# A change to a kernel

A Trainium2 kernel in Tile. Each change is traced through the code before it is run; then its result is given, and at the end why.

## The inputs

From the reference program:

~~~python
D_MODEL = 1024
BATCH = 1
SEQ = 512
DEPTH = 1
A_HEADS = 8
A_GROUPS = 2
A_HPG = A_HEADS // A_GROUPS
HEAD_DIM = 64
A_WIDTH = A_HEADS * HEAD_DIM
KV_WIDTH = A_GROUPS * HEAD_DIM
CMP_BLOCK = 32
CMP_STRIDE = 16
CMP_HIDDEN = 128
SLC_BLOCK = 64
SLC_TOP_N = 16
WINDOW = 512
Q_BLOCK = 128
ROPE_THETA = 10000.0
FORCE_SCORE = 1e30
B_HEADS = 4
B_KDIM = 128
B_VDIM = 128
B_FWIDTH = B_HEADS * B_KDIM
B_WIDTH = B_HEADS * B_VDIM
CHUNK = 64
NORM_EPS = 1e-5
IN_SPLITS = (A_WIDTH,
             6 * KV_WIDTH,
             A_HEADS * 3,
             A_WIDTH,
             B_FWIDTH,
             B_FWIDTH,
             B_WIDTH,
             B_WIDTH,
             D_MODEL,
             D_MODEL)
IN_WIDTH = sum(IN_SPLITS)
SPLIT_POINTS = tuple(int(v) for v in np.cumsum(IN_SPLITS)[:-1])
kernel_name = "nsa_hgrn2_gated_parallel_deepnorm"
_drawn_inputs = setup_inputs
def setup_inputs(seed: int = 0) -> dict:
    key = jax.random.key(seed)
    ks = jax.random.split(key, 20)
    beta = (8 * DEPTH) ** -0.25
    nrm = lambda k, shape, s: jax.random.normal(k, shape, jnp.float32) * s
    return {
        "x": nrm(ks[0], (BATCH, SEQ, D_MODEL), 1.0),
        "w_in": nrm(ks[1], (DEPTH, D_MODEL, IN_WIDTH), D_MODEL ** -0.5),
        "b_in": nrm(ks[2], (DEPTH, IN_WIDTH), 0.01),
        "pe_cmp_k": nrm(ks[3], (DEPTH, CMP_BLOCK, HEAD_DIM), 0.1),
        "w_cmp_k1": nrm(ks[4], (DEPTH, CMP_BLOCK * HEAD_DIM, CMP_HIDDEN), (CMP_BLOCK * HEAD_DIM) ** -0.5),
        "w_cmp_k2": nrm(ks[5], (DEPTH, CMP_HIDDEN, HEAD_DIM), CMP_HIDDEN ** -0.5),
        "pe_cmp_v": nrm(ks[6], (DEPTH, CMP_BLOCK, HEAD_DIM), 0.1),
        "w_cmp_v1": nrm(ks[7], (DEPTH, CMP_BLOCK * HEAD_DIM, CMP_HIDDEN), (CMP_BLOCK * HEAD_DIM) ** -0.5),
        "w_cmp_v2": nrm(ks[8], (DEPTH, CMP_HIDDEN, HEAD_DIM), CMP_HIDDEN ** -0.5),
        "hgrn_lb_logits": nrm(ks[9], (DEPTH + 1, B_FWIDTH), 0.1),
        "hgrn_norm_g": 1.0 + nrm(ks[10], (DEPTH, B_WIDTH), 0.01),
        "w_branch_a": nrm(ks[11], (DEPTH, A_WIDTH, D_MODEL), beta * A_WIDTH ** -0.5),
        "w_branch_b": nrm(ks[12], (DEPTH, B_WIDTH, D_MODEL), beta * B_WIDTH ** -0.5),
        "w_out": nrm(ks[13], (DEPTH, D_MODEL, D_MODEL), beta * D_MODEL ** -0.5),
        "ln_g": 1.0 + nrm(ks[14], (DEPTH, D_MODEL), 0.01),
        "ln_b": nrm(ks[15], (DEPTH, D_MODEL), 0.01),
    }
def setup_inputs(seed=0):
    import zlib
    import numpy as np
    out = dict(_drawn_inputs(seed))
    spreads = {}
    factors = {'b_in': 8.0,
     'pe_cmp_k': 8.0,
     'w_cmp_k1': 8.0,
     'w_cmp_k2': 8.0,
     'pe_cmp_v': 8.0,
     'w_cmp_v1': 5.123,
     'w_cmp_v2': 4.009,
     'hgrn_lb_logits': 8.0,
     'hgrn_norm_g': 8.0,
     'w_branch_a': 2.974,
     'ln_g': 5.75,
     'ln_b': 5.727}
    for name, (base, spread) in spreads.items():
        noise = np.random.default_rng([zlib.crc32(name.encode()), seed]).standard_normal(out[name].shape)
        drawn = base * np.exp(spread * noise) if base else spread * noise
        out[name] = __import__('jax').numpy.asarray(drawn.astype(out[name].dtype))
    for name, factor in factors.items():
        out[name] = (out[name] * factor).astype(out[name].dtype)
    return out
~~~

## The kernel

This version passes the check below. Parts that the changes do not touch are left out, as marked.

~~~python
from contextlib import ExitStack
import numpy as np
import concourse.bass as bass
import concourse.tile as tile
from concourse import mybir
from concourse._compat import with_exitstack
F32 = mybir.dt.float32
F32R = mybir.dt.float32r
I32 = mybir.dt.int32
AF = mybir.ActivationFunctionType
ALU = mybir.AluOpType
AX = mybir.AxisListType
S = 512
DM = 1024
P = 128
KT = DM // P
# ... lines 17 to 23 stand in the diff
    0, 512, 1280, 1304, 1816, 2328, 2840, 3352, 3864, 4888)
C_END = 5912
_COLS = {"kcmp": C_KV, "vcmp": C_KV + 128, "kslc": C_KV + 256, "v0": C_KV + 384,
         "kwin": C_KV + 512, "v1": C_KV + 640}
# ... lines 28 to 34 stand in the diff
NB = 4 + len(M_TILES)
NV, PV = 256 + 24, 320
BRANCH = [("b", 0), ("b", 2), ("b", 4), ("a", 0), ("a", 2), ("b", 6), ("a", 4), ("a", 6)]
def _columns(name):
# ... lines 39 to 42 left out
O_LB = NB
O_NG = O_LB + 8
O_PEK = O_NG + 4
O_PEV = O_PEK + 16
# ... lines 47 to 57 stand in the diff
        for run in list(self.runs):
            if run[1] <= self.now:
                wait = next(run[0], None)
                if wait is None:
                    self.runs.remove(run)
                else:
                    run[1] = self.now + wait
        for work in self.late:
# ... lines 66 to 71 stand in the diff
@with_exitstack
def layer_kernel(ctx: ExitStack, tc: tile.TileContext, xT, xn, w0, wi, wf, wv, small, brow, consts,
                 w1, w2, wbr, wout, lng, lnb, out):
    nc = tc.nc
    V, A, G = nc.vector, nc.scalar, nc.gpsimd
    class T:
        @staticmethod
        def matmul(*a, **k):
            return tc.keep_in_program_order(nc.tensor.matmul(*a, **k))
        @staticmethod
        def transpose(*a, **k):
            return tc.keep_in_program_order(nc.tensor.transpose(*a, **k))
    def dma(o, i):
# ... lines 85 to 92 stand in the diff
    pst = ctx.enter_context(tc.tile_pool(name="pst", bufs=2, space=bass.MemoryType.PSUM))
    pso = ctx.enter_context(tc.tile_pool(name="pso", bufs=2, space=bass.MemoryType.PSUM))
# ... lines 95 to 101 stand in the diff
        return pa.tile([P, 512], F32, name="pa", tag="pa")
    def PS():
        return pss.tile([P, 512], F32, name="pss", tag="pss")
    def PT():
        return pst.tile([P, 512], F32, name="pst", tag="pst")
    def PO():
        return pso.tile([P, 512], F32, name="pso", tag="pso")
    def dma_act(o, i):
        tc.keep_in_program_order(A.dma_start(o, i))
    def act_set(name):
        return tc.keep_in_program_order(A.preload_act_table_set(name)).ins
    def split2(src, dst_hi, dst_lo):
        A.copy(dst_hi, src)
        V.tensor_tensor(dst_lo, src, dst_hi.bitcast(F32), ALU.subtract)
    first = T2(), T2()
    halves = slice(0, 256), slice(256, 512)
    for n in halves:
        dma(first[0][:, n], xT[:, 0, n])
        dma_act(first[1][:, n], w0[0][:, n])
# ... lines 121 to 123 left out
    warm = PO()
    for _ in range(7):
        T.matmul(warm[:, 0:128], zero, zero, start=True, stop=True)
    sml = cst.tile([P, O_END], F32, name="sml")
    con = cst.tile([P, K_SM], F32, name="con")
    xh, xl = [], []
    fps = [PO(), PO(), PS(), PS()]
    for kt in range(KT):
        xr, wr = first if kt == 0 else (T2(), T2())
        if kt:
            dma(xr, xT[:, kt])
            dma(wr, w0[kt])
        if kt == 4:
            dma(sml, small)
        h, l, wh, wl = T2(dt=F32R), T2(dt=F32R), T2(dt=F32R), T2(dt=F32R)
        xh.append(h)
        xl.append(l)
        if kt == 0:
            for n in halves:
                A.copy(h[:, n], xr[:, n])
                tc.keep_in_program_order(V.tensor_copy(wh[:, n], wr[:, n]))
                tc.keep_in_program_order(V.tensor_tensor(l[:, n], xr[:, n], h[:, n].bitcast(F32), ALU.subtract))
                tc.keep_in_program_order(V.tensor_tensor(wl[:, n], wr[:, n], wh[:, n].bitcast(F32), ALU.subtract))
            for i, j in ((0, 0), (1, 0), (0, 1), (1, 1)):
                for a, b in ((wh, h), (wh, l), (wl, h)):
                    for m in (2 * j, 2 * j + 1):
                        T.matmul(fps[m][:, halves[i]], a[:, 128 * m:128 * m + 128], b[:, halves[i]],
                                 start=i == 0 and a is wh and b is h, stop=False)
# ... lines 152 to 161 left out
    raws, parts = {}, {}
    def load(i):
        if i < len(order) and i not in raws:
            raws[i] = strm.tile([P, 1024], F32, name="wraw", tag="wraw")
            dma(raws[i], wf[i] if i < len(M_TILES) else wbr[i - len(M_TILES)])
    def split(i):
        if i < len(order) and i not in parts:
            hi = strm.tile([P, 1024], F32R, name="whi", tag="whi")
            lo = strm.tile([P, 1024], F32R, name="wlo", tag="wlo")
            split2(raws[i], hi, lo)
            parts[i] = hi, lo
    for i in range(3):
        load(i)
    smask, cosT, sinT, amask = [T2() for _ in range(4)]
    dma(con, consts[:, 0:K_SM])
    for i, t in enumerate((smask, cosT, sinT, amask)):
        dma(t, consts[:, K_SM + 512 * i:K_SM + 512 * i + 512])
    ident = con[:, K_ID:K_ID + 128]
# ... lines 180 to 184 left out
    ones = cst.tile([P, 32], F32, name="ones")
    G.memset(ones, 1.0 / 128.0)
    hbias = cst.tile([P, NB], F32, name="hbias")
    epst = cst.tile([P, 1], F32, name="epst")
    G.memset(epst, EPS)
    V.tensor_scalar(hbias, sml[:, 0:NB], 0.5, None, ALU.mult)
    attn_sb = [T2() for _ in range(4)]
    for t in attn_sb:
        G.memset(t, 0.0)
    kcB = cst.tile([P, 32], F32, name="kcB")
    vv = cst.tile([P, 4, 2, 256], F32R, name="vv")
    asum = cst.tile([P, 4, 512], F32, name="asum")
    vcB = cst.tile([P, 128], F32, name="vcB")
    split(0)
    sig_f = []
    for m in range(4):
        s = T2()
        A.activation(s, fps[m], AF.Sigmoid, bias=bias(m))
        sig_f.append(s)
    split(1)
    weave = _Weave()
    def proj(name):
        i = M_INDEX[name]
        load(i + 3)
        split(i + 2)
        hi, lo = parts[i]
        ps = PA()
        for kt in range(KT):
            if kt % 2 == 0:
                weave.tick()
            c = slice(128 * kt, 128 * kt + 128)
# ... lines 216 to 274 stand in the diff
        ps = PA()
        for kt in range(KT):
            if kt % 2 == 0:
                weave.tick()
            T.matmul(ps, xh[kt][:, c], wis[kt][0], start=kt == 0, stop=False)
            T.matmul(ps, xh[kt][:, c], wis[kt][1], start=False, stop=False)
            T.matmul(ps, xl[kt][:, c], wis[kt][0], start=False, stop=kt == KT - 1)
        v = T2()
        tc.keep_in_program_order(V.tensor_tensor(v, ps, bri, ALU.add))
        vi.append(v)
    vtail = []
    def split_vtail():
        for k in range(2):
            raw, hi, lo = T2(NV), T2(NV, F32R), T2(NV, F32R)
            dma(raw, wv[k])
            split2(raw, hi, lo)
            vtail.append((hi, lo))
    def proj_v():
        i = M_INDEX["v0"]
        load(i + 3)
        split(i + 2)
        load(i + 4)
        for tt in range(4):
            c = slice(128 * tt, 128 * tt + 128)
            ps = PA()
            for kt in range(KT):
                if kt % 4 == 0:
                    weave.tick()
                if kt < 6:
                    n = slice(PV * (kt % 3), PV * (kt % 3) + NV)
                    hi, lo = (t[:, n] for t in parts[i + kt // 3])
                else:
                    hi, lo = vtail[kt - 6]
                T.matmul(ps[:, 0:NV], xh[kt][:, c], hi, start=kt == 0, stop=False)
                T.matmul(ps[:, 0:NV], xh[kt][:, c], lo, start=False, stop=False)
                T.matmul(ps[:, 0:NV], xl[kt][:, c], hi, start=False, stop=kt == KT - 1)
            v = T2(NV)
            tc.keep_in_program_order(V.tensor_tensor(v, ps[:, 0:NV], brv, ALU.add))
            vd = vv[:, tt].rearrange("p b (g c) -> p b g c", c=64)
            v4 = v[:, 0:256].rearrange("p (b g c) -> p b g c", b=2, c=64)
            split2(v4, vd[:, :, 0:4:3], vd[:, :, 1:3])
            G.tensor_copy(gat[:, tt], v[:, 256:NV])
            vts.append(vv[:, tt])
        gates()
        split(i + 3)
    def silu_tile(name):
        ps, m = proj(name)
        s, dst = T2(), T2()
        A.activation(s, ps, AF.Sigmoid, bias=bias(m))
# ... lines 324 to 326 left out
        ps, m = proj(name)
        r = T2()
        A.activation(r, ps, AF.Identity, bias=bias(m))
# ... lines 330 to 333 left out
        ps = PT()
# ... lines 335 to 354 left out
    def hgrn(h):
# ... lines 356 to 365 left out
        eb, e1, e2 = T2(), T2(), T2()
# ... lines 367 to 388 left out
        ps = transpose4(e2, 3)
# ... lines 390 to 394 left out
        at = attn_sb[h]
# ... lines 396 to 405 left out
        st = T2()
# ... lines 407 to 424 left out
    def hgrn_norm():
        while len(osq) < 4:
            yield 1
        yield D["n0"]
        pm = PS()
# ... lines 430 to 432 left out
        V.tensor_scalar(rs, pm, EPS, None, ALU.add)
        yield D["n1"]
# ... lines 435 to 438 left out
        exps.append(act_set("exp_and_others"))
        rms = []
        for h in range(4):
            rms.append(T2())
            for b in range(4):
                dma(rms[h][32 * b:32 * b + 32], rs[32 * h:32 * h + 32])
            yield 3
        yield D["n2"] - 9
        for h in range(4):
            while "zb%d" % h not in zs:
                yield 1
            o = osq[h][0]
            G.tensor_tensor(o, o, rms[h], ALU.mult)
# ... lines 452 to 454 left out
            split2(o, *ob[h])
            yield 1
    def cmp_hidden(a, de):
        tt = T2()
        for g in range(2):
            for r in range(2):
                dma(tt[64 * r:64 * r + 64, 256 * g:256 * g + 256],
# ... lines 462 to 464 left out
        for t in mvv:
            G.memset(t[:, :, :, 31], 0.0)
        yield D["c0"]
        pe = sml[:, (O_PEK, O_PEV)[a]:(O_PEK, O_PEV)[a] + 16]
        ttv = tt.rearrange("p (g n e) -> p g n e", g=2, e=8)
        for jh in range(2):
            V.tensor_tensor(mvv[jh][:, :, :, 0:31], ttv[:, :, jh:jh + 31].rearrange("p g n e -> p e g n"),
                            pe[:, 8 * jh:8 * jh + 8].unsqueeze(2).unsqueeze(3).to_broadcast([P, 8, 2, 31]),
                            ALU.add)
        mvs[a] = mv
    mvs, ready = [None, None], set()
    def cmp_kv():
# ... lines 477 to 482 stand in the diff
                T.matmul(hp[64 * a:64 * a + 64, 0:128], mvs[a][j // 8][:, 64 * (j % 8):64 * (j % 8) + 64],
                         w1s[a][j // 4][:, 128 * (j % 4):128 * (j % 4) + 128], start=j == 0, stop=j == 15)
            if j == 7:
                yield 1
        he, hs = T2(128), T2(128)
        A.activation(he, hp[:, 0:128], AF.Exp, scale=-1.0)
        V.tensor_scalar(he, he, 1.0, None, ALU.add)
# ... lines 490 to 495 stand in the diff
        V.tensor_copy(hT[:, 0:64], ps[:, 0:64])
# ... lines 497 to 502 stand in the diff
            T.matmul(ps[:, 64 + 64 * g:128 + 64 * g], hT[:, 64 + 128 * g:192 + 128 * g], w2s[:, 128:192],
                     start=False, stop=g == 1)
        for g in range(2):
            V.tensor_copy(kcB[64 * g:64 * g + 64], ps[64 * g:64 * g + 64, 32 * g:32 * g + 32])
        A.copy(vcB, ps[:, 64:192])
        ready.add("cmp")
    gat = cst.tile([P, 4, 24], F32, name="gat")
    gv = gat.rearrange("p i (h b) -> p i h b", b=3)
    def gates():
        gflat = gat.rearrange("p i c -> p (i c)")
        A.activation(gflat, gflat, AF.Exp, scale=-1.0)
        V.tensor_scalar(gflat, gflat, 1.0, 2.0, ALU.add, ALU.mult)
        V.reciprocal(gflat, gflat)
        V.tensor_tensor(gv[:, :, :, 0], gv[:, :, :, 0], rvalid.unsqueeze(2).to_broadcast([P, 4, 8]), ALU.mult)
        ready.add("gates")
    def rope(raw):
        rot, r = T2(), T2()
        for b in range(4):
            dma(rot[32 * b:32 * b + 32], raw[32 * (b ^ 1):32 * (b ^ 1) + 32])
        V.tensor_tensor(r, raw, cosT, ALU.mult)
        return r, rot
    KH = cst.tile([P, 2, 512], F32R, name="kh")
    KL = cst.tile([P, 2, 512], F32R, name="kl")
    def keys(br, raw):
        r, rot = rope(raw)
        yield D["r0"]
        V.tensor_tensor(rot, rot, sinT, ALU.mult)
        V.tensor_tensor(r, r, rot, ALU.add)
        split2(r, KH[:, br], KL[:, br])
        ready.add("keys%d" % br)
    QAB = {}
    def queries(m, q):
        r, rot = rope(q)
        yield D["r0"]
        V.tensor_tensor(rot, rot, sinT, ALU.mult)
        V.tensor_tensor(r, r, rot, ALU.add)
        QAB[m] = T2(dt=F32R), T2(dt=F32R)
# ... lines 540 to 547 stand in the diff
                gs = slice(64 * g, 64 * g + 64)
                T.matmul(pg[g][32 * m:32 * m + 32], kcB[gs], qraw[m][gs], start=True, stop=True)
        sT = T2(), T2()
        A.copy(sT[0], pg[0])
        V.tensor_copy(sT[1], pg[1])
        yield D["p2"]
# ... lines 554 to 559 stand in the diff
        V.tensor_tensor(s.rearrange("p (i m n) -> p i m n", i=4, n=32),
                        ps.rearrange("p (i m n) -> p i m n", i=4, n=32),
                        cmask.unsqueeze(2).to_broadcast([P, 4, 4, 32]), ALU.add)
        mx = SM(16, "mx")
        V.tensor_reduce(mx, s3, AX.X, ALU.max)
        V.tensor_tensor(s3, s3, mx.unsqueeze(2).to_broadcast([P, 16, 32]), ALU.subtract)
        A.activation(s, s, AF.Exp, scale=0.125)
        yield D["p0"]
        while "gates" not in ready:
            yield 1
        V.tensor_reduce(mx, s3, AX.X, ALU.add)
        V.reciprocal(mx, mx)
        mxm = mx.rearrange("p (i m) -> p i m", i=4)
# ... lines 573 to 649 stand in the diff
                rows = slice(32 * m, 32 * m + 32)
# ... lines 651 to 747 stand in the diff
                yield 1
            r = asum[:, m]
            V.tensor_tensor(r, r, zs["za%d" % m], ALU.mult)
            oa[m] = T2(dt=F32R), T2(dt=F32R)
            split2(r, *oa[m])
            yield 1
    oa = [None] * 4
    vi, vts, wis = [], [], []
    bri, brv = T2(), T2(NV)
# ... lines 757 to 772 stand in the diff
            dma(w1s[a][j], w1[a, :, 512 * j:512 * j + 512])
    nat = act_set("natural_log_exp_and_others")
    with tc.issue_after(nat):
        lower_bounds()
        for h in range(4):
            k, lf = T2(), T2()
            fg = sig_f[h]
            V.tensor_scalar(fg, fg, oml[:, h:h + 1], lb[:, h:h + 1], ALU.mult, ALU.add)
            V.tensor_scalar(k, fg, -1.0, 1.0, ALU.mult, ALU.add)
            A.activation(lf, fg, AF.Ln)
            klf[h] = k, lf
    exps.append(act_set("exp_and_others"))
    def cmp_tile(a, name):
        ps, m = proj(name)
# ... lines 787 to 789 left out
        weave.start(cmp_hidden(a, de))
    qraw = []
    def q_tile(m):
        qraw.append(evac("q%d" % m))
        weave.start(queries(m, qraw[m]))
    for t in range(4):
        weave.start(hgrn(t), D["h0"])
        proj_i(t)
    for name in SEQ:
        if name[1:] == "cmp":
            cmp_tile("kv".index(name[0]), name)
            if name[0] == "v":
                weave.start(cmp_kv())
            continue
        if name[0] == "k":
            weave.start(keys(int(name == "kwin"), evac(name)))
            continue
        if name[0] == "q":
            m = int(name[1])
            if m == 0:
                split_vtail()
            q_tile(m)
            if m == 1:
# ... lines 813 to 825 stand in the diff
            A.activation(t, ps, AF.Tanh, bias=hbias[:, m:m + 1], scale=0.5)
        V.scalar_tensor_tensor(z, t, 1.0, z, ALU.add, ALU.mult)
        zs[name] = z
    wo, woraw = [], {}
    def load_out(kt):
        if 0 <= kt < 8:
            woraw[kt] = [T2(), T2()]
            for hf in range(2):
                dma(woraw[kt][hf], wout[kt, :, 512 * hf:512 * hf + 512])
    def minus_mean(src, scale=1.0):
        s = SM(2, "rsum")
        for hf in range(2):
            A.activation(src[hf], src[hf], AF.Identity, scale=scale, accum_out=s[:, hf:hf + 1])
        nm = SM(1, "nm")
        V.tensor_scalar(nm, s[:, 0:1], s[:, 1:2], -1.0 / DM, ALU.add, ALU.mult)
        return nm
# ... lines 842 to 844 left out
    def split_out(kt):
        hl = [(T2(dt=F32R), T2(dt=F32R)) for _ in range(2)]
        nm = wmean[kt]
        for raw, (hi, lo) in zip(woraw[kt], hl):
            A.activation(hi, raw, AF.Identity, bias=nm)
            V.scalar_tensor_tensor(lo, raw, nm, hi.bitcast(F32), ALU.add, ALU.subtract)
        wo.append(hl)
# ... lines 852 to 855 left out
            split_out(n)
        if 0 <= n + 1 < 8:
            mean_out(n + 1)
    gm = {}
# ... lines 860 to 866 stand in the diff
            out_ahead(2 * i + "ab".index(c) - 16)
    y, rb = [], {}
    lg, lbn = [T2(), T2()], [T2(), T2()]
    for n, (mix, m0) in enumerate(BRANCH):
        i = len(M_TILES) + n
        load(i + 3)
        split(i + 2)
        hi, lo = parts[i]
        if mix == "a" and m0 == 0:
            weave.drain()
        for m in (m0, m0 + 1):
            ps = (PA, PS)[m % 2]()
            for kt in range(4):
                if kt % 2 == 0:
                    weave.tick()
                o4 = (oa if mix == "a" else ob)[kt]
                c = slice(512 * (m - m0) + 128 * kt, 512 * (m - m0) + 128 * kt + 128)
                T.matmul(ps, hi[:, c], o4[0], start=kt == 0, stop=False)
                T.matmul(ps, hi[:, c], o4[1], start=False, stop=False)
                T.matmul(ps, lo[:, c], o4[0], start=False, stop=kt == 3)
            r = T2()
            V.scalar_tensor_tensor(r, gm["g%s%d" % (mix, m)], 1.0, ps, ALU.add, ALU.mult)
            if mix == "b":
                rb[m] = r
            else:
                V.tensor_tensor(r, r, rb[m], ALU.add)
                hl = T2(dt=F32R), T2(dt=F32R)
                split2(r, *hl)
                y.append(hl)
        out_ahead(n)
    for hf in range(2):
        n = slice(512 * hf, 512 * hf + 512)
# ... lines 899 to 905 stand in the diff
        nm = minus_mean(res[tt], ALPHA)
        for hf in range(2):
            A.activation(res[tt][hf], res[tt][hf], AF.Identity, bias=nm)
    eye, r2h, r2l = T2(128, F32R), T2(256, F32R), T2(256, F32R)
    rlast = res[3][1][:, 256:512]
    V.tensor_copy(eye, ident)
    A.activation(r2h, rlast, AF.Identity, scale=2.0)
    V.scalar_tensor_tensor(r2l, rlast, 2.0, r2h.bitcast(F32), ALU.mult, ALU.subtract)
    def outputs(ps, tt, hf, a, b):
        c = slice(128 * tt, 128 * tt + 128)
        for kt in range(8):
            hi, lo = wo[kt][hf]
            T.matmul(ps, y[kt][0][:, c], hi[:, a:b], start=kt == 0, stop=False)
            T.matmul(ps, y[kt][0][:, c], lo[:, a:b], start=False, stop=False)
            T.matmul(ps, y[kt][1][:, c], hi[:, a:b], start=False, stop=kt == 7)
            yield kt
    for tt in range(3):
        bst = SM(12, "bst")
        xr = res[tt]
        bank = (PT, PO, PA)[tt]
        pso_ = bank(), bank()
        runs = [outputs(pso_[hf], tt, hf, 0, 512) for hf in range(2)]
        if tt == 0:
            for _ in zip(*runs):
                pass
        for hf in range(2):
            for _ in runs[hf]:
                pass
            V.scalar_tensor_tensor(xr[hf], pso_[hf], 0.5, xr[hf], ALU.mult, ALU.add)
            V.bn_stats(bst[:, 6 * hf:6 * hf + 6], xr[hf])
            V.tensor_tensor(xr[hf], xr[hf], lg[hf], ALU.mult)
        ag = SM(2, "ag")
        V.bn_aggr(ag, bst[:, 0:12])
        rs = SM(1, "rs")
        with tc.issue_after(nat):
            A.activation(rs, ag[:, 1:2], AF.Sqrt, bias=epst)
        V.reciprocal(rs, rs)
        for hf in range(2):
            V.scalar_tensor_tensor(xr[hf], xr[hf], rs[:, 0:1], lbn[hf], ALU.mult, ALU.add)
            dma(out[128 * tt:128 * tt + 128, 512 * hf:512 * hf + 512], xr[hf])
    xr, ss, junk = res[3], SM(4, "ss"), T2()
    for u, (hf, a, b) in enumerate(((0, 0, 512), (1, 0, 256))):
        ps = PS()[:, 0:b - a]
        for _ in outputs(ps, 3, hf, a, b):
            pass
        V.scalar_tensor_tensor(xr[hf][:, a:b], ps, 0.5, xr[hf][:, a:b], ALU.mult, ALU.add)
        A.activation(junk[:, 0:b - a], xr[hf][:, a:b], AF.Square, accum_out=ss[:, u:u + 1])
        V.tensor_tensor(xr[hf][:, a:b], xr[hf][:, a:b], lg[hf][:, a:b], ALU.mult)
    V.tensor_scalar(ss[:, 0:1], ss[:, 0:1], 1.0 / DM, EPS, ALU.mult, ALU.add)
    V.scalar_tensor_tensor(ss[:, 1:2], ss[:, 1:2], 1.0 / DM, ss[:, 0:1], ALU.mult, ALU.add)
    ps = PT()[:, 0:256]
    run = outputs(ps, 3, 1, 256, 512)
    next(run)
    T.matmul(ps, eye, r2h, start=False, stop=False)
    T.matmul(ps, eye, r2l, start=False, stop=False)
    for _ in run:
# ... lines 962 to 967 left out
    for hf, a, b, store in ((0, 0, 512, dma), (1, 0, 256, dma_act), (1, 256, 512, dma)):
# ... lines 969 to 988 left out
def kernel(**inputs):
    import concourse.bacc as _bacc
    from concourse.bass_utils import run_bass_kernel_spmd as _run
# ... lines 992 to 995 left out
    w0 = np.ascontiguousarray(w[:, C_F:C_F + 512].reshape(8, 128, 512))
    wi = np.ascontiguousarray(w[:, C_I:C_I + 512].reshape(8, 128, 512))
    wf = np.zeros((len(M_TILES), 128, 8, 128), f32)
# ... lines 999 to 1001 left out
    for m, name in enumerate(M_TILES):
        c = _columns(name)
        wf[m] = w[:, c].reshape(8, 128, 128).transpose(1, 0, 2)
# ... lines 1005 to 1007 left out
    for j in range(2):
        t = wf[M_INDEX["v%d" % j]].reshape(128, 1024)
# ... lines 1010 to 1018 left out
    w1 = np.stack([a[n][0].reshape(16, 128, 128).transpose(1, 0, 2).reshape(128, 2048)
                   for n in ("w_cmp_k1", "w_cmp_v1")])
    w2 = np.concatenate([a["w_cmp_k2"][0], a["w_cmp_k2"][0], a["w_cmp_v2"][0]], axis=1)
    wb = np.stack([a["w_branch_a"][0].reshape(2, 4, 64, 1024).transpose(1, 0, 2, 3).reshape(512, 1024),
                   a["w_branch_b"][0]]).reshape(2, 4, 128, 8, 128)
    wbr = np.stack([np.concatenate([wb["ab".index(c), :, :, m + j].transpose(1, 0, 2).reshape(128, 512)
                                    for j in range(2)], axis=1) for c, m in BRANCH])
    arrays_in = dict(
        xT=xT, xn=x, w0=w0, wi=wi,
# ... lines 1028 to 1034 stand in the diff
        arrays["in_%s_dram" % name] = v
        args.append(nc.dram_tensor("in_%s_dram" % name, v.shape, mybir.dt.from_np(v.dtype),
                                   kind="ExternalInput").ap())
    args.append(nc.dram_tensor("out_0_dram", (S, DM), F32, kind="ExternalOutput").ap())
    with tile.TileContext(nc) as tc:
# ... lines 1040 to 1042 left out
~~~

## The check

Each version is built for the chip and then run in the instruction-level simulator with its race detector on. The run must end, and the outputs must be finite and agree with the reference within bounds. A version can fail by a data race, a semaphore race, a deadlock, NaN or inf, wrong values, a read of memory that it has not written, or a refusal by the build. The simulator fills memory that was never written with NaN and refuses most reads of bytes that still belong to an earlier tile. Tile gives a tile its slot at its first write; tiles of one tag take their slots in the order in which the code first writes them, while other ready work may be reordered; a deadlock over slots is found when the kernel is built.

## Change 1, to the kernel above

~~~diff
--- before.py
+++ after.py
@@ -17,7 +17,6 @@
 NEG = -1.0e30
 ALPHA = 2.0 ** 0.25
 EPS = 1e-5
-ROWS, LAST = "ga1", "gb2"
 AHEAD = 1
 FIRST = 2.0 ** -64
 C_Q, C_KV, C_G, C_ZA, C_QB, C_F, C_I, C_ZB, C_GA, C_GB = (
@@ -28,7 +27,7 @@
 for _n, _c, _k in (("qb", C_QB, 4), ("q", C_Q, 4), ("zb", C_ZB, 4), ("za", C_ZA, 4),
                    ("ga", C_GA, 8), ("gb", C_GB, 8)):
     _COLS.update({"%s%d" % (_n, _i): _c + 128 * _i for _i in range(_k)})
-SEQ = "kcmp vcmp kslc kwin q0 q1 v zb0 q2 zb1 q3 zb2 zb3 za0 za1 za2 za3".split()
+SEQ = "kslc q0 kwin q1 v q2 q3 kcmp vcmp zb0 zb1 zb2 zb3 za0 za1 za2 za3".split()
 M_TILES = ("qb0 qb1 qb2 qb3 " + " ".join(SEQ).replace(" v ", " v0 v1 ") + " "
            "ga0 gb0 ga1 gb1 ga2 gb2 ga3 gb3 ga4 gb4 ga5 gb5 ga6 gb6 ga7 gb7").split()
 M_INDEX = {n: i for i, n in enumerate(M_TILES)}
@@ -47,11 +46,11 @@
 O_END = O_PEV + 16
 K_ID, K_TRI, K_CM, K_RV, K_SM, K_COS, K_SIN, K_MASK, K_END = (
     0, 128, 256, 384, 388, 900, 1412, 1924, 2436)
-D = dict(h0=8, h2=4, h3=6, h4=2, h5=8, h6=4, n0=3, n1=2, n2=9, c0=1, c1=6, c2=7, c3=7,
-         r0=5, p0=4, p1=9, p2=1, b0=2, a0=3, a1=0, a3=1, a4=1, a5=1, s0=15, s2=0, s3=1, a6=1, v0=2, v1=3, v2=2, v3=3, w0=2, w1=1, w2=2, w3=4, a7=2, a8=1)
+D = dict(h0=8, h2=4, h3=6, h4=2, h5=8, h6=4, n0=3, n1=2, n2=9, c0=1, c1=6, c2=7, c3=7, r0=5, p0=4, p1=9, p2=1,
+         s0=10, s2=0, s3=1, v0=10, v1=10, v2=9, v3=11, e0=4, e1=3, t0=2, t1=4, t2=3, t3=1, t4=2, a5=1)
 class _Weave:
     def __init__(self):
-        self.now, self.runs, self.late, self.edge = 0, [], [], 0
+        self.now, self.runs, self.late, self.held = 0, [], [], 0
     def start(self, chain, delay=0):
         self.runs.append([chain, self.now + delay])
     def tick(self):
@@ -66,6 +65,10 @@
             work()
         self.late.clear()
         self.now += 1
+    def claim(self, ticks):
+        while self.now < self.held:
+            yield 1
+        self.held = self.now + ticks
     def drain(self):
         while self.runs:
             self.tick()
@@ -85,8 +88,10 @@
         tc.keep_in_program_order(nc.sync.dma_start(o, i))
     cst = ctx.enter_context(tc.tile_pool(name="cst", bufs=1))
     strm = ctx.enter_context(tc.tile_pool(name="strm", bufs=3))
-    t2 = ctx.enter_context(tc.tile_pool(name="t2", bufs=63))
-    t4 = ctx.enter_context(tc.tile_pool(name="t4", bufs=4))
+    t2 = ctx.enter_context(tc.tile_pool(name="t2", bufs=57))
+    t4 = ctx.enter_context(tc.tile_pool(name="t4", bufs=3))
+    big = ctx.enter_context(tc.tile_pool(name="big", bufs=1))
+    turn = ctx.enter_context(tc.tile_pool(name="turn", bufs=1))
     sm = ctx.enter_context(tc.tile_pool(name="sm", bufs=8))
     pa = ctx.enter_context(tc.tile_pool(name="pa", bufs=2, space=bass.MemoryType.PSUM))
     pss = ctx.enter_context(tc.tile_pool(name="pss", bufs=2, space=bass.MemoryType.PSUM))
@@ -95,7 +100,11 @@
     def T2(n=512, dt=F32):
         return t2.tile([P, n], dt, name="t2", tag="t2")
     def T4():
-        return t4.tile([P, 2, 512], F32R, name="t4", tag="t4")
+        return t4.tile([P, 1024], F32R, name="t4", tag="t4")
+    def BIG():
+        return big.tile([P, 4096], F32, name="big", tag="big")
+    def TURN():
+        return turn.tile([P, 4096], F32R, name="turn", tag="turn")
     def SM(n, name):
         return sm.tile([P, n], F32, name="sm_" + name, tag="sm")
     def PA():
@@ -216,59 +225,6 @@
             T.matmul(ps, hi[:, c], xh[kt], start=kt == 0, stop=False)
             T.matmul(ps, hi[:, c], xl[kt], start=False, stop=False)
             T.matmul(ps, lo[:, c], xh[kt], start=False, stop=kt == KT - 1)
-        return ps, 4 + i
-    LOWER, UPPER, FULL = slice(0, 64), slice(64, 128), slice(0, 128)
-    narrow, half = [False], {}
-    ORDER = mybir.DependencyInfo(mybir.DependencyClass.Sync, mybir.DependencyReason.DATA)
-    def hand_over(*last):
-        step = tc.keep_in_program_order(G.nop()).ins
-        for m in last:
-            tc.add_manual_dep(step, m.ins.name, ORDER, reason="last product in the rows before")
-        return step
-    def take(step, m):
-        tc.add_manual_dep(m.ins, step.name, ORDER, reason="one bank, other rows of the array")
-    def proj_any(name):
-        return (proj, proj_rows)[M_INDEX[ROWS] <= M_INDEX[name] <= M_INDEX[LAST]](name)
-    def product(ps, i, kt, x, r, start, stop):
-        w, b = parts[i][x == 2], (xh, xl)[x == 1]
-        return T.matmul(ps, w[r, 128 * kt:128 * kt + 128], b[kt][r], start=start, stop=stop)
-    def products3(ps, i, kt):
-        for x in range(3):
-            product(ps, i, kt, x, FULL, kt == 0 and x == 0, kt == KT - 1 and x == 2)
-    def proj_rows(name):
-        i = M_INDEX[name]
-        load(i + 3)
-        split(i + 2)
-        if i not in half:
-            half[i] = PA()
-            for kt in range(4):
-                if kt % 2 == 0:
-                    weave.tick()
-                products3(half[i], i, kt)
-            narrow[0] = True
-        ps = half.pop(i)
-        weave.edge = weave.now
-        if i == M_INDEX[LAST]:
-            narrow[0] = False
-            for kt in range(4, KT):
-                if kt % 2 == 0:
-                    weave.tick()
-                products3(ps, i, kt)
-            return ps, 4 + i
-        weave.tick()
-        nxt = half[i + 1] = PA()
-        for q in range(8):
-            if q == 4:
-                step = hand_over(one, two)
-            if q in (2, 4, 6):
-                weave.tick()
-            lo, up = (LOWER, UPPER) if q < 4 else (UPPER, LOWER)
-            for x in range(3):
-                one = product(ps, i, 4 + q % 4, x, lo, False, q == 7 and x == 2)
-                two = product(nxt, i + 1, q % 4, x, up, q == 0 and x == 0, False)
-                if q == 4 and x == 0:
-                    take(step, one)
-                    take(step, two)
         return ps, 4 + i
     def proj_i(tt):
         c = slice(128 * tt, 128 * tt + 128)
@@ -477,6 +433,7 @@
         yield D["c1"]
         while None in mvs:
             yield 1
+        yield from weave.claim(5)
         hp = PS()
         for j in range(16):
             for a in range(2):
@@ -490,6 +447,7 @@
         V.reciprocal(he, he)
         V.tensor_tensor(hs, hp[:, 0:128], he, ALU.mult)
         yield D["c2"]
+        yield from weave.claim(2)
         ps = PT()
         T.transpose(ps[:, 0:128], hs, ident)
         hT = T2()
@@ -497,6 +455,7 @@
         V.tensor_copy(hT[:, 64:320].rearrange("p (g r n) -> p g r n", g=2, r=4),
                       ps[:, 64:128].rearrange("p (g n) -> p g n", g=2).unsqueeze(2).to_broadcast([P, 2, 4, 32]))
         yield D["c3"]
+        yield from weave.claim(2)
         ps = PT()
         T.matmul(ps[:, 0:64], w2s[:, 0:128], hT[:, 0:64], start=True, stop=False)
         for g in range(2):
@@ -540,8 +499,9 @@
         split2(r, *QAB[m])
     PTc = {}
     def cmp_scores():
-        while "cmp" not in ready:
-            yield 1
+        while "cmp" not in ready or len(qraw) < 4:
+            yield 1
+        yield from weave.claim(2)
         pg = PS(), PS()
         for m in range(4):
             for g in range(2):
@@ -554,6 +514,7 @@
         for g in range(2):
             weave.start(cmp_probs(g, sT[g]), 2 * g)
     def cmp_probs(g, src):
+        yield from weave.claim(2)
         ps = transpose4(src)
         s = T2()
         s3 = s.rearrange("p (x n) -> p x n", n=32)
@@ -573,77 +534,122 @@
         V.tensor_tensor(mxm, mxm, gv[:, :, 4 * g:4 * g + 4, 0], ALU.mult)
         V.tensor_tensor(s3, s3, mx.unsqueeze(2).to_broadcast([P, 16, 32]), ALU.mult)
         yield D["p1"]
+        yield from weave.claim(2)
         ps = transpose4(s)
         PTc[g] = T2()
         A.copy(PTc[g], ps)
     units = [(i, brs) for i in range(3, -1, -1) for brs in (((0,), (1,)) if i >= 2 else ((0, 1),))]
-    probs, pv_at = {}, [0]
-    slot, alone = [-1, 0], [False]
-    def visit(i):
-        if weave.now != slot[0]:
-            if narrow[0]:
-                if (weave.now - weave.edge) % D["w%d" % i]:
-                    return False
-            elif weave.now < slot[1]:
-                return False
-        slot[:] = weave.now, weave.now + D["v%d" % i]
-        return True
+    turned, spent, finished, accs = [0], [0], [0], {}
+    blocks = []
     def attn_scores():
-        while not {"keys0", "keys1", "gates"} <= ready or len(QAB) < 4:
-            yield 1
+        blocks.append(BIG())
         for u, (i, brs) in enumerate(units):
             n, nb = 128 * (i + 1), len(brs)
-            mn, den, ts = SM(8 * nb, "mn"), SM(8 * nb, "dn"), ([], [])
-            for ms in ((0, 1), (2, 3)) if u == 0 else ((0,), (1,), (2,), (3,)):
-                while u - pv_at[0] > 1 + (ms[0] == 0) or not visit(i):
+            for ms in ((0, 1, 2, 3),) if i == 0 else ((0, 1), (2, 3)):
+                while not {"keys%d" % b for b in brs} <= ready or not set(ms) <= set(QAB):
                     yield 1
-                dsts, alone[0] = {}, u > 0
+                yield from weave.claim(D["e0"])
+                nm = len(ms)
+                mn, den, ts = SM(2 * nm * nb, "mn"), SM(2 * nm * nb, "dn"), {}
+                dsts = {}
                 for z, m in enumerate(ms):
-                    if i or z == 0:
-                        pg = (PS(), PS()) if z == 0 else (PT(), PT())
+                    if i or z % 2 == 0:
+                        pg = (PS(), PS()) if z < nm // 2 else (PT(), PT())
                     qh, ql = (t[:, 128 * i:128 * i + 128] for t in QAB[m])
                     for s, (q, k) in enumerate(((qh, KH), (qh, KL), (ql, KH))):
                         for ab in range(2):
                             r = slice(64 * ab, 64 * ab + 64)
-                            d = dsts[m, ab] = pg[ab][:, 256 * z * (i == 0):][:, 0:nb * n]
+                            d = dsts[m, ab] = pg[ab][:, 256 * (z % 2) * (i == 0):][:, 0:nb * n]
                             if nb == 1:
                                 kk = k[r, brs[0], 0:n]
                             else:
                                 d, kk = d.rearrange("p (b k) -> p b k", b=2), k[r, :, 0:n]
                             T.matmul(d, q[r], kk, start=s == 0, stop=s == 2)
                 def masked(ms=ms, dsts=dsts, mn=mn, den=den, ts=ts, n=n, nb=nb):
-                    for m in ms:
+                    for z, m in enumerate(ms):
                         for ab in range(2):
-                            p = T2()
+                            p = ts[m, ab] = T2()
                             for x in range(nb):
-                                c, h = slice(n * x, n * x + n), 4 * nb * ab + nb * m + x
+                                c, h = slice(n * x, n * x + n), (ab * len(ms) + z) * nb + x
                                 V.tensor_tensor_reduce(out=p[:, c], in0=dsts[m, ab][:, c], in1=amask[:, 512 - n:512],
                                                        op0=ALU.add, op1=ALU.min, scale=-0.125, scalar=3.0e38,
                                                        accum_out=mn[:, h:h + 1])
                                 A.activation(p[:, c], p[:, c], AF.Exp, bias=mn[:, h:h + 1], scale=-1.0,
                                              accum_out=den[:, h:h + 1])
-                            ts[ab].append(p)
                 weave.late.append(masked)
-                yield D["a6"] * len(ms)
-            yield D["a0"]
-            V.reciprocal(den, den)
-            den3 = den.rearrange("p (h b) -> p h b", b=nb)
-            V.tensor_tensor(den3, den3, gv[:, i, :, 1 + brs[0]:1 + brs[0] + nb], ALU.mult)
+                weave.start(soften(u, ms, ts, den), D["e1"])
+                yield D["v%d" % i]
+    def soften(u, ms, ts, den):
+        i, brs = units[u]
+        n, nb, nm = 128 * (i + 1), len(brs), len(ms)
+        while "gates" not in ready:
+            yield 1
+        V.reciprocal(den, den)
+        den4 = den.rearrange("p (g m b) -> p g m b", g=2, m=nm)
+        gate = gv[:, i, :, 1 + brs[0]:1 + brs[0] + nb].rearrange("p (g m) b -> p g m b", g=2)
+        V.tensor_tensor(den4, den4, gate[:, :, ms[0]:ms[0] + nm], ALU.mult)
+        for ab in range(2):
+            for z, m in enumerate(ms):
+                for x in range(nb):
+                    c, h = slice(n * x, n * x + n), (ab * nm + z) * nb + x
+                    if z % 2:
+                        A.mul(ts[m, ab][:, c], ts[m, ab][:, c], den[:, h:h + 1])
+                    else:
+                        V.tensor_scalar(ts[m, ab][:, c], ts[m, ab][:, c], den[:, h:h + 1], None, ALU.mult)
+        yield D["t0"]
+        while turned[0] < u:
+            yield 1
+        nst = nb * (i + 1)
+        view = blocks[0].rearrange("p (c h s) -> p c h s", h=8, s=32)
+        for ab in range(2):
+            for m in ms:
+                V.transpose(view[:, 0:4 * nst, 4 * ab + m], ts[m, ab][:, 0:128 * nst].rearrange("p (c s) -> p c s", s=32))
+        if ms[-1] == 3:
+            yield D["t3"]
+            while spent[0] < u:
+                yield 1
+            w = TURN()
+            to = w.bitcast(F32)[:, 0:1024 * nst].rearrange("p (c a x) -> p c a x", a=4, x=256)
+            of = blocks[0][:, 0:1024 * nst].rearrange("p (c b x) -> p c b x", b=4, x=256)
+            for a in range(4):
+                for b in range(4):
+                    dma(to[32 * b:32 * b + 32, :, a], of[32 * a:32 * a + 32, :, b])
+            turned[0] = u + 1
+            yield D["t1"]
+            for st in range(nst):
+                weave.start(values(u, st, w[:, 1024 * st:1024 * st + 1024]), D["t4"] * st)
+    def values(u, st, wf):
+        i, brs = units[u]
+        br, j = brs[st // (i + 1)], st % (i + 1)
+        hi = T4()
+        split2(wf.bitcast(F32), hi, wf)
+        yield D["t2"]
+        if (br, j) == (0, 0):
+            accs[i] = PO(), PO()
+        for ab in range(2):
+            for k, t in enumerate((hi, wf)):
+                T.matmul(accs[i][ab], vts[j][:, br, 128 * ab:128 * ab + 128],
+                         t.rearrange("p (a g x) -> p a g x", a=4, g=2)[:, :, ab],
+                         start=(br, j) == (0, 0) and k == 0, stop=(br, j) == (1, i) and k == 1)
+        if st == (i + 1) * len(brs) - 1:
+            spent[0] += 1
+        if (br, j) == (1, i):
+            acc, o = accs[i], T2()
             for ab in range(2):
-                for m in range(4):
-                    for x in range(nb):
-                        c, k = slice(n * x, n * x + n), slice(4 * nb * ab + nb * m + x, 4 * nb * ab + nb * m + x + 1)
-                        if m % 2:
-                            A.mul(ts[ab][m][:, c], ts[ab][m][:, c], den[:, k])
-                        else:
-                            V.tensor_scalar(ts[ab][m][:, c], ts[ab][m][:, c], den[:, k], None, ALU.mult)
-                probs[u, ab] = ts[ab]
-    def attn_values():
+                own, other = slice(64 * ab, 64 * ab + 64), slice(64 - 64 * ab, 128 - 64 * ab)
+                A.copy(o[own], acc[ab][other])
+                s, t = (x.rearrange("p (a m s) -> p a m s", a=4, m=4) for x in (o, acc[ab]))
+                dst = asum[own, :, 128 * i:128 * i + 128].rearrange("p m (a s) -> p a m s", a=4)
+                if "sum" in ready:
+                    V.tensor_tensor(o[own], o[own], acc[ab][own], ALU.add)
+                    V.tensor_tensor(dst, dst, s[own], ALU.add)
+                else:
+                    V.tensor_tensor(dst, s[own], t[own], ALU.add)
+            finished[0] += 1
+    def attn_sum():
         while len(PTc) < 2:
             yield 1
-        for _ in range(6):
-            if weave.now != slot[0] or not alone[0]:
-                yield 1
+        yield from weave.claim(3)
         pc = [PO(), PO(), PT(), PT()]
         for g in range(2):
             for m in range(4):
@@ -651,97 +657,14 @@
                 T.matmul(pc[m][64 * g:64 * g + 64], vcB[rows, 64 * g:64 * g + 64], PTc[g][rows],
                          start=True, stop=True)
         for m in (2, 3, 0, 1):
-            (A.copy, V.tensor_copy)[m % 2](asum[:, m], pc[m])
-        yield 1
-        accs, prev, owed, flip = {}, [], [], [0]
-        def operands(it, ab, k, r):
-            i, br, j, pts = it
-            return accs[i][ab], vts[j][r, br, 128 * ab:128 * ab + 128], pts[k][r, ab]
-        def bank(it):
-            if it[1:3] == (0, 0):
-                accs[it[0]] = PO(), PO()
-            return it[1:3] == (0, 0), it[1:3] == (1, it[0])
-        def whole(it):
-            begin, end = bank(it)
-            for ab in range(2):
-                for k in range(2):
-                    T.matmul(*operands(it, ab, k, FULL), start=begin and k == 0, stop=end and k == 1)
-            finish(it)
-        def row_half(it, q, step=None):
-            begin, end = (bank(it)[0], False) if step is None else (False, it[1:3] == (1, it[0]))
-            for k in range(2):
-                ms = []
-                for ab in range(2):
-                    ms.append(T.matmul(*operands(it, ab, k, UPPER if q ^ ab else LOWER), start=begin and k == 0,
-                                       stop=end and k == 1))
-                    if step and k == 0:
-                        take(step, ms[-1])
-            return ms
-        def first(it):
-            owed.append((it, 1 - flip[0], hand_over(*row_half(it, flip[0]))))
-            flip[0] ^= 1
-        def second():
-            row_half(*owed[0])
-            finish(owed.pop()[0])
-        def finish(it):
-            i, br, j, pts = it
-            if (br, j) == (1, i):
-                acc, o = accs[i], T2()
-                for ab in range(2):
-                    own, other = slice(64 * ab, 64 * ab + 64), slice(64 - 64 * ab, 128 - 64 * ab)
-                    A.copy(o[own], acc[ab][other])
-                    V.tensor_tensor(o[own], o[own], acc[ab][own], ALU.add)
-                dst = asum[:, :, 128 * i:128 * i + 128]
-                V.tensor_tensor(dst, dst, o.rearrange("p (m q) -> p m q", m=4), ALU.add)
-        for u, (i, brs) in enumerate(units):
-            n = 128 * (i + 1)
-            while (u, 1) not in probs or len(vts) < 4:
-                yield 1
-            yield D["a1"]
-            steps = [(x, j) for x in range(len(brs)) for j in range(i + 1)]
-            for at in (steps,) if i == 0 and not narrow[0] else [[s] for s in steps]:
-                while not visit(i):
-                    yield 1
-                done = []
-                for x, j in at:
-                    k = slice(n * x + 128 * j, n * x + 128 * j + 128)
-                    pq = (PS(), PS()) if done else (PT(), PT())
-                    for ab in range(2):
-                        for m in range(4):
-                            o = 256 * ab + 64 * m
-                            for h in range(2):
-                                r = slice(64 * h, 64 * h + 64)
-                                T.transpose(pq[h][:, o:o + 64], probs[u, ab][m][r, k], ident[r, r])
-                    done.append((x, j, pq))
-                if at[-1] == steps[-1]:
-                    pv_at[0] = u + 1
-                if owed:
-                    second()
-                while prev and not narrow[0]:
-                    whole(prev.pop(0))
-                for x, j, pq in done:
-                    pts = T4(), T4()
-                    for h in range(2):
-                        split2(pq[h].rearrange("p (z q) -> p z q", q=64),
-                               *(t.rearrange("p b (m h q) -> p (b m) h q", m=4, h=2)[:, :, h] for t in pts))
-                    prev.append((i, brs[x], j, pts))
-                    if narrow[0]:
-                        yield D["a7"]
-                        if owed:
-                            second()
-                        if len(prev) > 1 and narrow[0]:
-                            first(prev.pop(0))
-                    else:
-                        yield D["a3"]
-                        if len(at) > 1 and x == 0:
-                            whole(prev.pop(0))
-            if not narrow[0]:
-                yield D["a4"]
-                while owed or prev:
-                    second() if owed else whole(prev.pop(0))
-        while owed or prev:
-            yield 1
-            second() if owed else whole(prev.pop(0))
+            c = 512 - 128 * finished[0]
+            if c:
+                (A.copy, V.tensor_copy)[m % 2](asum[:, m, 0:c], pc[m][:, 0:c])
+            if c < 512:
+                V.tensor_tensor(asum[:, m, c:512], asum[:, m, c:512], pc[m][:, c:512], ALU.add)
+        ready.add("sum")
+        while finished[0] < 4:
+            yield 1
         yield D["a5"]
         for m in range(4):
             while "za%d" % m not in zs:
@@ -757,16 +680,18 @@
     dma(bri, brow[:, 0:512].to_broadcast([P, 512]))
     dma(brv, brow[:, 512:512 + NV].to_broadcast([P, NV]))
     qs = []
+    wish = TURN()
     for m in range(4):
-        his = T4()
+        his = wish[:, 1024 * m:1024 * m + 1024]
         for kt in (2 * m, 2 * m + 1):
-            raw, hi, lo = T2(), his[:, kt % 2], T2(dt=F32R)
+            raw, hi, lo = T2(), his[:, 512 * (kt % 2):512 * (kt % 2) + 512], T2(dt=F32R)
             dma(raw, wi[kt])
             split2(raw, hi, lo)
             wis.append((hi, lo))
         qs.append(silu_tile("qb%d" % m))
     w2s = T2(192)
-    w1s = [[T2() for _ in range(4)] for _ in range(2)]
+    w1b = BIG()
+    w1s = [[w1b[:, 2048 * a + 512 * j:2048 * a + 512 * j + 512] for j in range(4)] for a in range(2)]
     dma(w2s, w2)
     for a in range(2):
         for j in range(4):
@@ -813,13 +738,13 @@
                 weave.start(hgrn_norm(), D["s2"])
             if m == 3:
                 weave.start(cmp_scores(), D["s3"])
-                weave.start(attn_scores(), D["s0"])
-                weave.start(attn_values())
+                weave.start(attn_sum())
             continue
         if name == "v":
+            weave.start(attn_scores(), D["s0"])
             proj_v()
             continue
-        ps, m = proj_any(name)
+        ps, m = proj(name)
         z, t = T2(), T2()
         A.activation(z, ps, AF.Identity, bias=bias(m))
         with tc.issue_after(exps[-1]):
@@ -860,7 +785,7 @@
     for i in range(8):
         for c in "ab":
             name = "g%s%d" % (c, i)
-            ps, m = proj_any(name)
+            ps, m = proj(name)
             gm[name] = T2()
             with tc.issue_after(exps[-1]):
                 A.activation(gm[name], ps, AF.Tanh, bias=hbias[:, m:m + 1], scale=0.5)
@@ -899,7 +824,8 @@
         dma(lg[hf], lng[:, n].to_broadcast([P, 512]))
         dma(lbn[hf], lnb[:, n].to_broadcast([P, 512]))
     nat = act_set("sqrt_and_others")
-    res = [[T2(), T2()] for _ in range(4)]
+    resb = BIG()
+    res = [[resb[:, 1024 * tt + 512 * hf:1024 * tt + 512 * hf + 512] for hf in range(2)] for tt in range(4)]
     for tt in range(4):
         for hf in range(2):
             dma(res[tt][hf], xn[128 * tt:128 * tt + 128, 512 * hf:512 * hf + 512])
@@ -1028,7 +954,7 @@
         wf=wf.reshape(len(M_TILES), 128, 1024), wv=wv[6:], small=small, brow=brow, consts=_constants(),
         w1=w1, w2=w2, wbr=wbr, wout=a["w_out"][0].reshape(8, 128, 1024),
         lng=a["ln_g"][0:1], lnb=a["ln_b"][0:1])
-    nc = _bacc.Bacc("TRN2", target_bir_lowering=False, num_devices=1)
+    nc = _bacc.Bacc("TRN2", target_bir_lowering=False, num_devices=1, dynamic_dma_scratch_size=1024)
     arrays, args = {}, []
     for name, v in arrays_in.items():
         v = np.ascontiguousarray(v)
~~~

### Trace

1. Hunks in order.
 - Constants: `ROWS, LAST` dropped; `SEQ` reordered; `D` retimed.
 - `_Weave`: `edge` becomes `held`; `claim` added.
 - Pools: `t2` 63→57, `t4` 4→3, new `big` and `turn` (bufs=1, 16 KiB each).
 - `proj_rows` and its hand-overs removed.
 - `claim` added to the cmp chains.
 - Attention: probabilities are transposed by VectorE 32×32 blocks into `BIG`, then 16 DMAs into `TURN`, then `values` in the PO banks. `attn_values` becomes `attn_sum`.
 - The hi halves of `wis` move into `TURN`; `w1s` and `res` move into `BIG`.
 - `attn_scores` starts at "v"; `proj_any` becomes `proj`; DMA scratch becomes 1024.

2. Space, in bytes per partition.
 - t2 57·2048=116736, t4 12288, big and turn 32768, strm 9·4096=36864: 198656.
 - Printed cst tiles, padded to 32: sml 86·4=344, so 352 (NB=42), con 1568, ones 128, hbias 192, epst 32, kcB 128, vv 8192, asum 8192, vcB 512, gat 384, KH and KL 8192: 27872. sm is at most 8·64=512. Sum 227040.
 - 224 KiB less 1024 is about 228,200, so about 1,150 remain for left-out small tiles. The old sum was 210656 against about 212,800. The left-out tiles cannot be counted, but they fitted in about 2,200 before. Both `dma` and `dma_act` issue from sync and scalar, and the Trainium skill's DMA page ties the SBUF descriptor scratch to the GpSimd path, so the smaller scratch starves nothing printed. Tight, not shown to overflow.

3. Does the block transpose give the right layout? `V.transpose` yields view[32a+k, c, h, s] = p[32a+s, 32c+k]. With c=4·st+b, the DMA `dma(to[32 * b:...,:, a], of[32 * a:..., :, b])` puts query 32a+s, key 128·st+32b+k at partition 32b+k, column (a,h,s). `values` picks `[:, :, ab]`, giving columns (a,m,s), and `dst` is rearranged "p m (a s) -> p a m s". Heads are 4·ab+m in both the gates and the view. Layout agrees. For u=4, nst=4 and br=st//2, matching columns n·x. All eight h are written before the DMA, since (0,1) precedes (2,3).

4. Operands. The VectorE transpose is SBUF to SBUF in 32×32 blocks, as the skill's Vector page has it. `V.tensor_tensor(dst, s[own], t[own])` has one PSUM input. The `values` matmul has a 3-D moving operand [P,4,128] and a flat [P,512] output; counts agree at 512. The score code rearranges its output explicitly, so a shape check in the builder is a small open risk.

5. Does `BIG` deadlock? `blocks` takes its slot only when `w1b` is released, after cmp_kv's products. Count ticks from SEQ's start: kslc 0–3, q0 4–7, kwin 8–11, q1 12–15, v 16–23 (8 ticks), q2 24–27, q3 28–31, kcmp 32–35, vcmp 36–39.
 - attn_scores starts at 26; keys0 is ready at 9, QAB[1] at 21. held=30. soften at 29, first `V.transpose` at 31.
 - QAB[3] appears at 37, after attn_scores looks, so the second half runs at 38 (held 42). soften 41, transposes 43, turn DMAs 44, `values(0,0)` starts 47, its products at 49.
 - cmp_kv: 40+6=46, claim passes, w1 products at 46 and 47.
 PE order is therefore w1 products (47) before values (49). The margin is two ticks, but it is the right way round.

6. The sync queue: the turn DMAs of tick 44 block everything behind them until the w1 products. Those need `tt` DMAs of ticks 36 and 40, w1 loaded long before, and weights for zb1, loaded by `load(i + 3)` three tiles earlier. All lie ahead of tick 44 in the queue. No cycle there.

7. PO banks: `accs[i] = PO(), PO()` holds both banks until (1,i). If `attn_sum` takes `pc = [PO(), PO(), ...]` in between, its products sit ahead of the closing ones in PE order and wait for ever. No flag guards this, so count.
 - u1: scores at 51 (held 55) and 62 (held 66); cmp_kv claims at 55 and 66.
 - cmp_scores 68; cmp_probs 70 and 72.
 - soften at 65, transposes 67, turn 68 (spent=1 since 60), values(1,·) products 73, 76, 80, 84. accs[3] closes at 84, finished=1.
 - u2: scores 74 and 83 (held 87). cmp_probs claim again at 87 and 89, so PTc is complete at 89.
 - attn_sum sees it at 90 and claims at 91.
 - u2's turn at 89, values(2,0) at 92, PO taken at 94.
 At 91 no accumulator is open. The evacuation copies columns 0:384 and adds 384:512, which accs[3] wrote at 84. "sum" is then set and later units add.

8. Later trips: values(2) 94–101, u3 turn 109, closing 121; u4 turn 128 with spent=4, closing 144; u5 scores 132, turn after 144. `drain` before the first "a" branch runs the rest. TURN and T4 readers precede the next writer in PE order.

9. Does `t2` run out?
 - Tick 47: xh/xl 16, amask, qraw 4, QAB 8, p 8, w2s, compression inputs, norm tiles: about 53, part in left-out lines.
 - Tick 132: xh/xl 16, ob 8, za 4, amask 1, gm 15, QAB 8 is 52. u5's eight `p` are written after the score products that free QAB, giving about 52, plus a few out-weight tiles and one `o`. Near 57 but within it.
 - The tail loses eight `res` tiles for six slots, which helps.

10. PSUM hazards: scores keep row half ab in its own bank; in i==0 the z groups are finished before the next `start`. `values` uses full rows. With the row-tile interleave removed, no two row tiles share a live bank, and hand-overs are no longer needed.

11. `resb` waits for `blocks`; its readers ended by the drain, so its DMAs clear. `M_INDEX` drives weights, and v0/v1 stay adjacent.

12. Weighing: the riskiest access is the PO pair in `attn_sum`, closed by `yield from weave.claim(3)` landing at 91 between 84 and 94; the `blocks` slot is next. Remaining risks are t2 or slot deadlock through left-out lines, then the space margin. The forecast is a pass.

Verdict before the run: it passes the check (chance of passing: 75 in 100).

### Result

The version passed the check.

## Why change 1 passed

A near version deadlocked:

~~~text
DeadlockException: Deadlock detected!
Tile t4_513 (needed by I-517, InstTensorCopy from kernel.py::121) is waiting for a slot of tag 't4' (without tag= or offset=, a tile's tag is its name) of pool 't4' (bufs=3); all of that tag's slots are held by t4_375, t4_421, t4_467.
If the tiles on a line above must be live at the same time, raise bufs= for their tag or give some of them another tag.
  line 949, in kernel: with tile.TileContext(nc) as tc:
~~~

From that version to this one (the hunks that bear on the fault; 6 others are left out):

~~~diff
--- before.py
+++ after.py
@@ -101,7 +101,9 @@
         return t2.tile([P, n], dt, name="t2", tag="t2")
     def T4():
-        return t4.tile([P, 2, 512], F32R, name="t4", tag="t4")
+        return t4.tile([P, 1024], F32R, name="t4", tag="t4")
     def BIG():
         return big.tile([P, 4096], F32, name="big", tag="big")
+    def TURN():
+        return turn.tile([P, 4096], F32R, name="turn", tag="turn")
     def SM(n, name):
         return sm.tile([P, n], F32, name="sm_" + name, tag="sm")
@@ -666,8 +681,9 @@
     dma(brv, brow[:, 512:512 + NV].to_broadcast([P, NV]))
     qs = []
+    wish = TURN()
     for m in range(4):
-        his = T4()
+        his = wish[:, 1024 * m:1024 * m + 1024]
         for kt in (2 * m, 2 * m + 1):
-            raw, hi, lo = T2(), his[:, kt % 2], T2(dt=F32R)
+            raw, hi, lo = T2(), his[:, 512 * (kt % 2):512 * (kt % 2) + 512], T2(dt=F32R)
             dma(raw, wi[kt])
             split2(raw, hi, lo)
~~~

The easiest place to break is the pool cut `bufs=4` to `bufs=3` on `t4`. `proj_i` multiplies by `wis[kt][0]` for all eight `kt`, and no `proj_i` is issued before the loop over `m` has written all four pairs. Four 1024-column tiles are therefore live together. The kernel before the change gave them four slots.

The near version kept `his = T4()` with three slots. Its message fits that: `t4_513` waits while `t4_375`, `t4_421`, `t4_467` hold every slot, one tile per trip, 46 numbers apart. The blocked I-517 is likely the `A.copy` of `split2`. The last readers of the three are the products of `proj_i(3)`, which stand in PE order behind products of `proj_i(0)` that read the fourth.

This version writes `wish = TURN()` and `his = wish[:, 1024 * m:1024 * m + 1024]`: four slices, 4096 columns, one tile. `t4` then serves only `hi = T4()` in `values`, whose two products follow three ticks later. `TURN` is next written at tick 44 from the start of `SEQ`, after every `proj_i`.

The rule, from the message and the code: tiles live together need as many slots. `while spent[0] < u` similarly puts the old unit's products before the next `TURN()`; no run shown tests its absence.

On a chip. No chip run of this version is shown, and a pass in the simulator leaves that open.

The trace in hindsight. The forecast was right. Steps 5 and 7 carried it; the cut of `t4` against four `his` tiles was never counted.

Step 5, "`values(0,0)` starts 47, its products at 49": with `t1=4`, `t2=3` they fall at 49 and 52, and "two ticks" is five.

Step 7, "spent=1 since 60": 57. "73, 76, 80, 84": 76, 77, 79, 81, so `accs[3]` closes at 81. "92, PO taken at 94": 94 and 97. Tick 91 still lies between.

Step 8, "94–101": 94–100; "closing 121": 120; "closing 144": 141. u5's "turn after 144" falls at 142, one tick after `spent` reaches 5.

Step 5 skipped VectorE: transposes traced at 31 precede the `mvv` adds at 41, so only reordering frees `BIG`. Steps 2 and 9 rested on left-out lines; the pass settles space and `t2`.

To carry over. When a change cuts a pool's `bufs`, count the tiles of that tag that a setup loop writes before their first common reader is issued, and check that each one past the new count has moved to another tile.
